# A change to a kernel

A Trainium2 kernel in Tile for eight cores. Each change is traced through the code before it is run; then its result is given, and at the end why.

## The inputs

From the reference program:

~~~python
D_MODEL = 1024
BATCH = 1
SEQ = 1024
DEPTH = 1
GRID_W = 64
NA_WIDTH = D_MODEL // 2
NA_HEADS = 8
NA_HEAD_DIM = NA_WIDTH // NA_HEADS
WIN_ROWS_MAX = 8
WIN_COLS = 16
POOL_WIDTH = D_MODEL - NA_WIDTH
POOL_WINDOWS = (2, 4, 8, 16)
POOL_GROUPS = len(POOL_WINDOWS)
POOL_GROUP_DIM = POOL_WIDTH // POOL_GROUPS
MIX_WIDTH = NA_WIDTH + POOL_WIDTH
IN_WIDTH = 3 * NA_WIDTH + POOL_WIDTH
D_FF = -(-8 * D_MODEL // (3 * 256)) * 256
EPS = 1e-6
kernel_name = "hybrid_neighbourhood_attn_multiscale_pool_block"
_drawn_inputs = setup_float32
def setup_float32(seed: int = 0) -> dict:
    key = jax.random.key(0)
    ks = jax.random.split(key, 14)
    f32 = jnp.float32
    nrm = lambda k, shape, fan_in: jax.random.normal(k, shape, f32) * fan_in ** -0.5
    gain = lambda k, shape: 1.0 + 0.02 * jax.random.normal(k, shape, f32)
    return {
        "x": jax.random.normal(ks[0], (BATCH, SEQ, D_MODEL), f32),
        "norm1_g": gain(ks[1], (DEPTH, D_MODEL)),
        "w_in": nrm(ks[2], (DEPTH, D_MODEL, IN_WIDTH), D_MODEL),
        "q_norm_g": gain(ks[3], (DEPTH, NA_HEAD_DIM)),
        "k_norm_g": gain(ks[4], (DEPTH, NA_HEAD_DIM)),
        "rpb": 0.1 * jax.random.normal(ks[5], (DEPTH, NA_HEADS, 2 * WIN_ROWS_MAX - 1, 2 * WIN_COLS - 1), f32),
        "w_pool": nrm(ks[6], (DEPTH, POOL_GROUPS, POOL_GROUP_DIM, POOL_GROUP_DIM), POOL_GROUP_DIM),
        "pool_scale": gain(ks[7], (DEPTH, POOL_WIDTH)),
        "w_out": nrm(ks[8], (DEPTH, MIX_WIDTH, D_MODEL), MIX_WIDTH),
        "norm2_g": gain(ks[9], (DEPTH, D_MODEL)),
        "w_gate": nrm(ks[10], (DEPTH, D_MODEL, D_FF), D_MODEL),
        "w_up": nrm(ks[11], (DEPTH, D_MODEL, D_FF), D_MODEL),
        "w_down": nrm(ks[12], (DEPTH, D_FF, D_MODEL), D_FF),
    }
def setup_float32(seed=0):
    import zlib
    import numpy as np
    out = dict(_drawn_inputs(seed))
    spreads = {}
    factors = {'norm1_g': 4.401,
     'q_norm_g': 8.0,
     'k_norm_g': 8.0,
     'rpb': 17.868,
     'pool_scale': 4.978,
     'norm2_g': 12.57}
    for name, (base, spread) in spreads.items():
        noise = np.random.default_rng([zlib.crc32(name.encode()), seed]).standard_normal(out[name].shape)
        drawn = base * np.exp(spread * noise) if base else spread * noise
        out[name] = __import__('jax').numpy.asarray(drawn.astype(out[name].dtype))
    for name, factor in factors.items():
        out[name] = (out[name] * factor).astype(out[name].dtype)
    return out
def setup_inputs():
    return {k: jnp.asarray(v).astype(jnp.bfloat16) for k, v in setup_float32(0).items()}
~~~

## The kernel

This version passes the check below. Lines that stand in the diff are not repeated here, as marked.

~~~python
import numpy as np
import ml_dtypes
from concourse import mybir
import concourse.bass as bass
from concourse.libnrt import PhysicalAddress, get_dma_mask_from_physical, logical_to_physical_core_id
BF = mybir.dt.bfloat16
F32 = mybir.dt.float32
ALU = mybir.AluOpType
ACTF = mybir.ActivationFunctionType
POOL_ENG = mybir.EngineType.Pool
# ... lines 11 to 16 stand in the diff
G4 = ("core_a", "core_b")
def input_shard_spec():
    return {
        "rpb": (None, G4, None, None),
        "w_pool": (None, G4, None, None),
        "pool_scale": (None, G4),
        "w_gate": (None, None, "hbm"),
        "w_up": (None, None, "hbm"),
        "w_down": (None, "hbm", None),
    }
def _slot_block(s, k):
    if s == 0:
        return (7, 0, 1, 2, 3, 4)[k]
    return (0, 7, 6, 5, 4, 3)[k]
def _tokens(b):
    r = np.arange(16)[:, None]
    i = np.arange(8)[None, :]
    return (r * 64 + 8 * b + i).reshape(-1)
def _tables():
    t = np.arange(1024)
    row_start = np.clip(np.arange(16) - 4, 0, 8)
    col_start = np.clip(np.arange(64) - 8, 0, 48)
    r, c = t // 64, t % 64
    rv = (r[None, :] >= row_start[r][:, None]) & (r[None, :] < row_start[r][:, None] + 8)
    cv = (c[None, :] >= col_start[c][:, None]) & (c[None, :] < col_start[c][:, None] + 16)
    mask = np.where(rv & cv, 0.0, BIG)
    out = np.zeros((8, 128, 1408), np.float32)
    for g, w in enumerate((2, 4, 8, 16)):
        lo, hi = np.clip(t - w // 2, 0, 1024), np.clip(t + w // 2, 0, 1024)
        band = ((t[:, None] >= lo[None, :]) & (t[:, None] < hi[None, :])) / (hi - lo)[None, :]
        band = band - np.eye(1024)
        for s in range(2):
            tok = [_tokens(_slot_block(s, k)) for k in range(6)]
            sub = lambda a, b: band[np.ix_(tok[a], tok[b])]
            mats = [sub(0, 1), sub(1, 1), sub(2, 1), sub(1, 2), sub(2, 2), sub(3, 2)]
            for j in (2, 3, 4):
                assert np.array_equal(sub(j - 1, j), mats[3])
                assert np.array_equal(sub(j, j), mats[4])
                assert np.array_equal(sub(j + 1, j), mats[5])
            msk = lambda a, b: mask[np.ix_(tok[b], tok[a])]
            inner = [msk(1, 2), msk(2, 2), msk(3, 2)]
            for j in (2, 3, 4):
                for d in range(3):
                    assert np.array_equal(msk(j - 1 + d, j), inner[d])
            edge = [msk(1, 1), msk(2, 1)]
            out[2 * g + s] = np.concatenate(mats + inner + edge, axis=1)
    return out.astype(ml_dtypes.bfloat16)
def kernel(tc, ins, outs):
    nc = tc.nc
    out = outs[0]
    x = ins["x"][0]
    tab_d = nc.inline_tensor(_tables(), name="tables")
    def partner_send(cc, dst, src, sem):
        for arm in tc.SwitchCoreId([POOL_ENG], n=128):
            pa = PhysicalAddress.from_phys(logical_to_physical_core_id(arm.logical ^ 1), node_id=arm.node_id_4)
            cc.remote_dma(dst, src, remote_sem=sem, pid=pa.pnc, routing_id=pa.rid, dma_engine_mask=0xFFFF)
    with (
        tc.sbuf_pool(name="const", bufs=1) as cp,
        tc.sbuf_pool(name="work", bufs=2) as wk,
        tc.psum_pool(name="big", bufs=3) as pbig,
        tc.psum_pool(name="tr", bufs=2) as ptr,
        tc.psum_pool(name="mid", bufs=1) as pmid,
        tc.psum_pool(name="xo", bufs=2) as pxo,
    ):
        pid = nc.sync.partition_id()
# ... lines 82 to 89 stand in the diff
                                base=0, pattern=[[-1, 128]], channel_multiplier=1)
        mhalf = cp.tile([128, 8], F32, name="mhalf")
        nc.vector.memset(mhalf[:], -0.5)
        gains = cp.tile([16, 128], BF, name="gains")
        nc.scalar.dma_start(out=gains[0:8, :], in_=ins["norm1_g"][0].rearrange("(c p) -> c p", p=128))
        nc.scalar.dma_start(out=gains[8:16, :], in_=ins["norm2_g"][0].rearrange("(c p) -> c p", p=128))
        gains3 = cp.tile([3, 128], BF, name="gains3")
        for n, name in enumerate(("q_norm_g", "k_norm_g")):
            nc.scalar.dma_start(out=gains3[n:n + 1, :].rearrange("o (t d) -> o t d", t=2),
                                in_=ins[name][0:1].unsqueeze(1).to_broadcast([1, 2, 64]))
        nc.scalar.dma_start(out=gains3[2:3, :], in_=ins["pool_scale"][0:1])
        wpool = cp.tile([128, 128], BF, name="wpool")
        zn = cp.tile([120, 2, 24], BF, name="zn")
        rpb = ins["rpb"][0]
        for h in range(2):
            win_ap = rpb[h]
            src = bass.AP(tensor=win_ap.tensor, offset=win_ap.offset, ap=[[1, 8], [31, 15], [1, 24]])
            nc.gpsimd.dma_start(out=zn[:, h, :], in_=src)
        nc.gpsimd.dma_start(out=wpool[:], in_=ins["w_pool"][0, 0])
        xv = x.rearrange("(r b i) d -> r b i d", r=16, b=8)
        wv = ins["w_in"][0].rearrange("(c p) (f g n) -> p f c g n", p=128, f=4, g=4)
        xs = cp.tile([128, 4, 1024], BF, name="xs")
        win = cp.tile([128, 4, 8, 128], BF, name="win")
        tab = cp.tile([128, 1408], BF, name="tab")
        xres = cp.tile([128, 1024], BF, name="xres")
        def load_x(j):
            blk = nc.s_assert_within((j - 1) + hlf * (9 - 2 * j), 0, 7)
# ... lines 117 to 131 stand in the diff
            if len(chain) >= DEPTH:
                tc.add_manual_dep(one, chain[-DEPTH].name, SYNC)
            chain.append(one)
        prefetch(xres[:], x[bass.ds(pid * 128, 128)])
        wout = cp.tile([128, 8, 1024], BF, name="wout")
        wo_d = ins["w_out"][0].rearrange("(c p) d -> p c d", p=128)
        for c in (4, 5, 6, 7, 0, 1, 2, 3):
            prefetch(wout[:, c], wo_d[:, c])
        wg = cp.tile([128, 8, 1408], BF, name="wg")
        wu = cp.tile([128, 8, 1408], BF, name="wu")
        wd = cp.tile([128, 11, 1024], BF, name="wd")
        wg_d = ins["w_gate"][0].rearrange("(c p) f -> p c f", p=128)
        wu_d = ins["w_up"][0].rearrange("(c p) f -> p c f", p=128)
        wd_d = ins["w_down"][0].rearrange("(c p) d -> p c d", p=128)
        for a, b in ((0, 512), (512, 1024), (1024, 1408)):
            for c in range(0, 8, 2):
                prefetch(wg[:, c:c + 2, a:b], wg_d[:, c:c + 2, a:b])
                prefetch(wu[:, c:c + 2, a:b], wu_d[:, c:c + 2, a:b])
        for c in range(11):
            prefetch(wd[:, c], wd_d[:, c])
        gath = [cp.tile([128, 8, w], BF, name=f"gath{n}") for n, w in enumerate(PIECES)]
        sel = cp.tile([120, 31, 8], BF, name="sel")
# ... lines 154 to 170 stand in the diff
        gqk = cp.tile([128, 4], F32, name="gqk")
        zs = cp.tile([120, 2, 24], BF, name="zs")
        bint = cp.tile([128, 2, 384], BF, name="bint")
        bedge = cp.tile([128, 2, 256], BF, name="bedge")
        sndp = cp.tile([128, 8, 64], BF, name="sndp")
        rcvp = cp.tile([128, 8, 64], BF, name="rcvp")
        snda = cp.tile([128, 8, 64], BF, name="snda")
# ... lines 178 to 194 stand in the diff
            nc.vector.tensor_scalar(msx[:, 0, sl], ssx[:, sl], EPS, None, op0=ALU.add)
            nc.vector.tensor_scalar(msx[:, 1, sl], ssx[:, sl], EPS, EPS, op0=ALU.add, op1=ALU.mult)
# ... lines 197 to 212 stand in the diff
        def norm_apply(ps, rs):
            nb = wk.tile([128, 256], BF, name="nb")
            nc.vector.tensor_tensor(heads(nb[:]), heads(ps[:]), pairs(rs[:]).unsqueeze(3).to_broadcast([128, 2, 2, 64]), op=ALU.mult)
            return nb
        def norm_turn(nb):
            tp = ptr.tile([128, 8, 128], BF, name="tr")
# ... lines 219 to 310 stand in the diff
                    nc.tensor.matmul(bv[:, :, kr, :], lhsT=sel[:, 15 - kr:31 - kr].rearrange("p a b -> p (a b)"),
# ... lines 312 to 334 stand in the diff
            nc.vector.tensor_tensor_reduce(sb[:, 0:nk], sp[:, 0:nk], bias, op0=ALU.add, op1=ALU.min,
                                           scale=1.0, scalar=3e38, accum_out=mn[:])
            pb = wk.tile([128, 384], BF, name="pb")
            nc.scalar.activation(pb[:, 0:nk], sb[:, 0:nk], ACTF.Exp, scale=-1.0, bias=mn[:])
            st[u] = (keys, pb)
        def turn(u):
            keys, pb = st[u]
            nk = len(keys)
            tp = ptr.tile([128, 8, 128], BF, name="tr")
# ... lines 344 to 477 stand in the diff
                gus[f] = pbig.tile([128, 2, 2, 128], F32, name="big")
            gu = gus[f]
# ... lines 480 to 496 stand in the diff
        pso = cp.tile([128, 1024], BF, name="pso")
        psr = cp.tile([128, 1024], BF, name="psr")
        for n in range(2):
            dp = pbig.tile([128, 512], F32, name="big")
            for f in range(11):
                nc.tensor.matmul(dp[:], lhsT=act[:, f, 1], rhs=wd[:, f, n * 512:(n + 1) * 512], start=(f == 0), stop=(f == 10))
            nc.scalar.copy(pso[:, n * 512:(n + 1) * 512], dp[:])
        with tc.collective(replica_groups=GROUPS, stream="c5", shared_outs=[psr[:]], sems=1) as cc:
# ... lines 505 to 521 stand in the diff
                    node = arm.node_id_4
                    mine = arm.logical % 8
                    home = logical_to_physical_core_id(arm.logical - mine)
                    me = logical_to_physical_core_id(arm.logical)
                    pa = PhysicalAddress.from_phys(home, node_id=node)
                    mask = get_dma_mask_from_physical(me, home)
                    if mine:
                        cc.remote_dma(every[:, mine], every[:, 0], remote_sem=sem, pid=pa.pnc, routing_id=pa.rid, dma_engine_mask=mask)
                    else:
                        cc.wait_entry_barrier(synchronizes=[])
                        total = sum(bin(get_dma_mask_from_physical(logical_to_physical_core_id(arm.logical + r), home)).count("1")
                                    for r in range(1, 8))
                        cc.wait_inc(sem, total, acquire=[every[:, 1:8]])
            nc.sync.dma_start(out=odst[:, :, cs], in_=every[:])
~~~

## The check

Each version is built for the chip and then run in the instruction-level simulator with its race detector on. The run must end, and the outputs must be finite and agree with the reference within bounds. A version can fail by a data race, a semaphore race, a deadlock, NaN or inf, wrong values, a read of memory that it has not written, or a refusal by the build. The simulator fills memory that was never written with NaN and refuses most reads of bytes that still belong to an earlier tile. Tile gives a tile its slot at its first write; tiles of one tag take their slots in the order in which the code first writes them, while other ready work may be reordered; a deadlock over slots is found when the kernel is built.

## Change 1, to the kernel above

~~~diff
--- before.py
+++ after.py
@@ -11,6 +11,7 @@
 GROUPS = [list(range(8))]
 EPS = 1e-6
 DEPTH = 2
+ON_DVE = (2, 6)
 PIECES = (256, 256, 256, 256)
 SYNC = mybir.DependencyInfo(mybir.DependencyClass.Sync, mybir.DependencyReason.DATA)
 BIG = 1e30
@@ -82,8 +83,10 @@
         grp = nc.s_assert_within(pid >> 1, 0, 3)
         hlf = pid & 1
         vpid = nc.vector.partition_id()
-        vh = nc.s_assert_within((vpid & 1) * 16, 0, 16)
-        vn = nc.s_assert_within(((vpid + 1) & 1) * 16, 0, 16)
+        one = vpid & 1
+        vh = nc.s_assert_within(one * 16, 0, 16)
+        vn = nc.s_assert_within(16 - one * 16, 0, 16)
+        jpos = {j: nc.s_assert_within((j - 1) + one * (5 - 2 * j), 0, 3) for j in (1, 2, 3, 4)}
         ident = cp.tile([128, 128], BF, name="ident")
         nc.gpsimd.memset(ident[:], 1.0)
         nc.gpsimd.affine_select(out=ident[:], in_=ident[:], compare_op=ALU.is_equal, fill=0.0,
@@ -117,15 +120,17 @@
             nc.sync.dma_start(out=xs[:, j - 1], in_=xv[:, bass.ds(blk, 1)])
         def load_w(f):
             nc.sync.dma_start(out=win[:, f], in_=wv[:, f, :, bass.ds(grp, 1), :])
+        tab_row = tab_d[bass.ds(pid, 1)]
+        load_x(1)
+        load_x(2)
+        load_w(1)
+        load_w(0)
+        load_x(3)
+        nc.sync.dma_start(out=tab[:, 768:1408], in_=tab_row[:, :, 768:1408])
+        load_w(2)
         load_x(4)
-        load_w(1)
-        load_x(1)
-        load_w(2)
         load_w(3)
-        load_x(2)
-        load_x(3)
-        load_w(0)
-        nc.sync.dma_start(out=tab[:], in_=tab_d[bass.ds(pid, 1)])
+        nc.sync.dma_start(out=tab[:, 0:768], in_=tab_row[:, :, 0:768])
         chain = []
         def prefetch(out_ap, in_ap):
             one = nc.sync.dma_start(out=out_ap, in_=in_ap).ins
@@ -154,17 +159,23 @@
         nc.gpsimd.memset(sel[:], -1.0)
         nc.gpsimd.affine_select(out=sel[:], in_=sel[:], compare_op=ALU.is_equal, fill=0.0, base=-127,
                                 pattern=[[1, 31], [15, 8]], channel_multiplier=1)
-        act1 = cp.tile([128, 4 * 128 + 130 + 4 * 128 + 3 * 130], BF, name="act1")
-        V = {4: act1[:, 512:642], **{j: act1[:, 1154 + 130 * (j - 1):1154 + 130 * j] for j in (1, 2, 3)}}
-        U = {j: act1[:, 642 + 128 * n:642 + 128 * (n + 1)] for n, j in enumerate((4, 1, 2, 3))}
-        for j in (1, 2, 3, 4):
-            nc.gpsimd.memset(V[j].rearrange("p (h d) -> p h d", h=2)[:, :, 64:65], 1.0)
-        exs = act1[:, 384:898]
-        exr = cp.tile([128, 514], BF, name="exr")
+        perm = cp.tile([128, 128], BF, name="perm")
+        permf = cp.tile([128, 128], F32, name="permf")
+        swap = lambda t: t.rearrange("p (r s c) -> p s r c", r=2, s=2)
+        nc.gpsimd.tensor_copy(swap(perm[:]), ident[:].rearrange("p (s r c) -> p s r c", r=2, s=2))
+        nc.gpsimd.tensor_copy(permf[:], perm[:])
+        ones = cp.tile([128, 64], BF, name="ones")
+        nc.gpsimd.memset(ones[:], 1.0)
+        onesf = cp.tile([128, 128], F32, name="onesf")
+        nc.gpsimd.memset(onesf[:], 1.0)
+        act1 = cp.tile([128, 12, 128], BF, name="act1")
+        kT = {j: act1[:, j - 1] for j in (1, 2, 3, 4)}
+        V = {4: act1[:, 4], 1: act1[:, 9], 2: act1[:, 10], 3: act1[:, 11]}
+        U = {4: act1[:, 5], 1: act1[:, 6], 2: act1[:, 7], 3: act1[:, 8]}
+        exs = act1[:, 3:7]
+        exr = cp.tile([128, 4, 128], BF, name="exr")
         qT = cp.tile([128, 4, 128], BF, name="qT")
         xT = cp.tile([128, 4, 8, 128], BF, name="xT")
-        order = (4, 1, 2, 3)
-        pos = {j: n for n, j in enumerate(order)}
         msx = cp.tile([128, 3, 4], F32, name="msx")
         ssx = cp.tile([128, 4], F32, name="ssx")
         gT = cp.tile([128, 16], F32, name="gT")
@@ -178,17 +189,17 @@
         rcva = cp.tile([128, 8, 64], BF, name="rcva")
         h2o = cp.tile([128, 8, 128], BF, name="h2o")
         h2r = cp.tile([128, 8, 128], BF, name="h2r")
-        x1 = cp.tile([128, 1024], F32, name="x1")
+        def half(pool, name):
+            return pool.tile([128, 256], F32, name=name)
         def x_stats(j):
             junk = wk.tile([128, 1024], BF, name="junk")
-            nc.scalar.activation(junk[:], xs[:, j - 1], ACTF.Square, scale=1.0 / 32, accum_out=ssx[:, pos[j]:pos[j] + 1])
+            nc.scalar.activation(junk[:], xs[:, j - 1], ACTF.Square, scale=1.0 / 32, accum_out=ssx[:, j - 1:j])
         def x_turn(j):
-            n = pos[j]
             tp = ptr.tile([128, 8, 128], BF, name="tr")
             for c in range(8):
                 nc.tensor.transpose(tp[:, c], xs[:, j - 1, c * 128:(c + 1) * 128], ident[:])
             for c in (0, 4):
-                nc.vector.tensor_tensor(xT[:, n, c:c + 4], tp[:, c:c + 4],
+                nc.vector.tensor_tensor(xT[:, j - 1, c:c + 4], tp[:, c:c + 4],
                                         gT[:, c:c + 4].unsqueeze(2).to_broadcast([128, 4, 128]), op=ALU.mult)
         def x_scale(n):
             sl = slice(n, n + 2)
@@ -197,16 +208,16 @@
             nc.gpsimd.tensor_tensor(msx[:, 2, sl], msx[:, 0, sl], mhalf[:, 0:2], op=ALU.pow)
         def proj(o, f, j):
             for c in range(8):
-                nc.tensor.matmul(o, lhsT=xT[:, pos[j], c], rhs=win[:, f, c], start=(c == 0), stop=(c == 7))
+                nc.tensor.matmul(o, lhsT=xT[:, j - 1, c], rhs=win[:, f, c], start=(c == 0), stop=(c == 7))
         heads = lambda t: t.rearrange("p (n h d) -> p n h d", n=2, h=2)
         pairs = lambda t: t.rearrange("p (n h) -> p n h", n=2)
-        def norm_stats(ps, sl):
+        def norm_stats(ps, n):
             jk = wk.tile([128, 256], BF, name="jk")
             nc.scalar.activation(jk[:], ps[:], ACTF.Square, scale=0.125)
             ss = wk.tile([128, 4], F32, name="ss")
             nc.vector.tensor_reduce(ss[:], jk[:].rearrange("p (a d) -> p a d", d=64), axis=mybir.AxisListType.X, op=ALU.add)
             rr = wk.tile([128, 4], F32, name="rr")
-            nc.vector.tensor_tensor(pairs(rr[:]), pairs(ss[:]), msx[:, 1, sl].unsqueeze(2).to_broadcast([128, 2, 2]), op=ALU.add)
+            nc.vector.tensor_tensor(pairs(rr[:]), pairs(ss[:]), msx[:, 1, n:n + 2].unsqueeze(2).to_broadcast([128, 2, 2]), op=ALU.add)
             rs = wk.tile([128, 4], F32, name="rs")
             nc.gpsimd.tensor_tensor(rs[:], rr[:], mhalf[:, 0:4], op=ALU.pow)
             return rs
@@ -219,92 +230,19 @@
             for n in range(2):
                 nc.tensor.transpose(tp[:, n], nb[:, n * 128:(n + 1) * 128], ident[:])
             return tp
-        def put_v(j, ps):
-            n = pos[j]
-            nc.scalar.activation(V[j].rearrange("p (h d) -> p h d", h=2)[:, :, 0:64], ps.rearrange("p (h d) -> p h d", h=2),
-                                 ACTF.Copy, scale=msx[:, 2, n:n + 1])
-        def put_u(j, ps):
-            n = pos[j]
-            nc.scalar.activation(U[j], ps, ACTF.Copy, scale=msx[:, 2, n:n + 1])
+        def values_of(dst, f, j0, j1):
+            ps = half(pxo, "xo")
+            for n, j in enumerate((j0, j1)):
+                proj(ps[:, 128 * n:128 * n + 128], f, j)
+            for n, j in enumerate((j0, j1)):
+                nc.scalar.activation(dst[j], ps[:, 128 * n:128 * n + 128], ACTF.Copy, scale=msx[:, 2, j - 1:j])
         def spin(n):
             junk = pmid.tile([128, 512], F32, name="mid")
             for _ in range(n):
                 nc.tensor.matmul(junk[:, 0:128], lhsT=ident[:], rhs=ident[:], start=True, stop=True)
-        manual = tc.manual_schedule(engines={mybir.EngineType.PE, mybir.EngineType.DVE, mybir.EngineType.Activation})
-        manual.__enter__()
-        gps = pmid.tile([128, 20], BF, name="mid")
-        nc.tensor.transpose(gps[:, 0:16], gains[:], ident[0:16, 0:16])
-        nc.vector.tensor_copy(gT[:], gps[:, 0:16])
-        x_stats(4)
-        x_turn(4)
-        spin(10)
-        x_stats(1)
-        x_turn(1)
-        x_scale(0)
-        kA = pbig.tile([128, 256], F32, name="big")
-        proj(kA[:, 0:128], 1, 4)
-        proj(kA[:, 128:256], 1, 1)
-        rsA = norm_stats(kA, slice(0, 2))
-        nc.vector.tensor_copy(zs[:, :, 8:16], zn[:, :, 8:16])
-        nc.vector.tensor_copy(zs[:, :, 0:8], zn[:, :, bass.ds(vh, 8)])
-        nc.vector.tensor_copy(zs[:, :, 16:24], zn[:, :, bass.ds(vn, 8)])
-        vu = pbig.tile([128, 2, 2, 128], F32, name="big")
-        proj(vu[:, 0, 0], 2, 4)
-        proj(vu[:, 0, 1], 2, 1)
-        put_v(4, vu[:, 0, 0])
-        put_v(1, vu[:, 0, 1])
-        nbA = norm_apply(kA, rsA)
-        proj(vu[:, 1, 0], 3, 4)
-        proj(vu[:, 1, 1], 3, 1)
-        tp = norm_turn(nbA)
-        put_u(4, vu[:, 1, 0])
-        put_u(1, vu[:, 1, 1])
-        nc.vector.tensor_copy(act1[:, 384:512], tp[:, 0])
-        nc.vector.tensor_copy(act1[:, 0:128], tp[:, 1])
-        with tc.collective(replica_groups=GROUPS, stream="c1", shared_outs=[exr[:]], sems=1) as cc:
-            (sem,) = cc.sems
-            partner_send(cc, exr[:], exs, sem)
-            cc.wait_inc(sem, 16, acquire=[exr[:]])
-        x_turn(2)
-        x_stats(2)
-        x_turn(3)
-        x_stats(3)
-        x_scale(2)
-        kB = pbig.tile([128, 256], F32, name="big")
-        proj(kB[:, 0:128], 1, 2)
-        proj(kB[:, 128:256], 1, 3)
-        rsB = norm_stats(kB, slice(2, 4))
-        qa = pbig.tile([128, 256], F32, name="big")
-        proj(qa[:, 0:128], 0, 1)
-        proj(qa[:, 128:256], 0, 2)
-        rqa = norm_stats(qa, slice(1, 3))
-        gps = pmid.tile([128, 4], BF, name="mid")
-        nc.tensor.transpose(gps[:, 0:3], gains3[:], ident[0:3, 0:3])
-        nc.vector.tensor_copy(gqk[:, 0:3], gps[:, 0:3])
-        nc.vector.scalar_tensor_tensor(gqk[:, 3:4], gqk[:, 0:1], -0.125, gqk[:, 1:2], op0=ALU.mult, op1=ALU.mult)
-        pscale = gqk[:, 2:3]
-        nbB = norm_apply(kB, rsB)
-        vu = pbig.tile([128, 2, 2, 128], F32, name="big")
-        proj(vu[:, 0, 0], 2, 2)
-        proj(vu[:, 0, 1], 2, 3)
-        put_v(2, vu[:, 0, 0])
-        put_v(3, vu[:, 0, 1])
-        tp = norm_turn(nbB)
-        nc.vector.tensor_copy(act1[:, 128:384], tp[:, 0:2].rearrange("p a b -> p (a b)"))
-        proj(vu[:, 1, 0], 3, 2)
-        proj(vu[:, 1, 1], 3, 3)
-        nqa = norm_apply(qa, rqa)
-        put_u(2, vu[:, 1, 0])
-        put_u(3, vu[:, 1, 1])
-        qb = pbig.tile([128, 256], F32, name="big")
-        proj(qb[:, 0:128], 0, 4)
-        proj(qb[:, 128:256], 0, 3)
-        rqb = norm_stats(qb, slice(0, 4, 3))
-        tp = norm_turn(nqa)
-        nc.vector.tensor_scalar(qT[:, 1:3], tp[:, 0:2], gqk[:, 3:4], None, op0=ALU.mult)
-        for h in range(2):
+        def biases(h):
             for dst, m0, o0, no in ((bedge, 1152, 1, 2), (bint, 768, 0, 3)):
-                bp = pxo.tile([128, 512], F32, name="xo")
+                bp = pbig.tile([128, 512], F32, name="big")
                 bv = bp[:, 0:128 * no].rearrange("p (o k i) -> p o k i", o=no, k=16)
                 nc.tensor.matmul(bp[:, 0:128 * no], lhsT=ident[:], rhs=tab[:, m0:m0 + 128 * no], start=True, stop=False)
                 for kr in range(16):
@@ -312,23 +250,23 @@
                                      rhs=zs[:, h, 8 * o0:8 * o0 + 8 * no].rearrange("p (o i) -> p o i", o=no),
                                      start=False, stop=(kr == 15))
                 nc.scalar.copy(dst[:, h], bp[:, 0:128 * no])
-        nqb = norm_apply(qb, rqb)
-        tp = norm_turn(nqb)
-        nc.vector.tensor_scalar(qT[:, 0:4:3], tp[:, 0:2], gqk[:, 3:4], None, op0=ALU.mult)
-        vsrc = {5: exr[:, 128:258], **V}
+        vsrc = {5: exr[:, 1], **V}
         units = [(j, h) for j in (1, 2, 3, 4) for h in range(2)]
         st = {}
         def scores(u):
             j, h = units[u]
             keys = [1, 2] if j == 1 else [j - 1, j, j + 1]
-            nk = len(keys) * 128
             hp = slice(64 * h, 64 * h + 64)
             sp = pbig.tile([128, 512], F32, name="big")
             own = [k for k in keys if k < 5]
-            nc.tensor.matmul(sp[:, 0:len(own) * 128], lhsT=qT[hp, pos[j]],
-                             rhs=act1[hp, 128 * (own[0] - 1):128 * own[-1]], start=True, stop=True)
+            nc.tensor.matmul(sp[:, 0:len(own) * 128], lhsT=qT[hp, j - 1], rhs=act1[hp, own[0] - 1:own[-1]], start=True, stop=True)
             if 5 in keys:
-                nc.tensor.matmul(sp[:, 256:384], lhsT=qT[hp, pos[j]], rhs=exr[hp, 0:128], start=True, stop=True)
+                nc.tensor.matmul(sp[:, 256:384], lhsT=qT[hp, j - 1], rhs=exr[hp, 0], start=True, stop=True)
+            st[u] = (keys, sp)
+        def softmax(u):
+            j, h = units[u]
+            keys, sp = st[u]
+            nk = len(keys) * 128
             sb = wk.tile([128, 384], F32, name="sb")
             mn = wk.tile([128, 1], F32, name="mn")
             bias = bedge[:, h] if j == 1 else bint[:, h]
@@ -344,134 +282,188 @@
             for n in range(nk):
                 nc.tensor.transpose(tp[:, n], pb[:, n * 128:(n + 1) * 128], ident[:])
             pt = wk.tile([128, 3, 128], BF, name="pt")
-            if u in (2, 6):
+            if u in ON_DVE:
                 nc.vector.tensor_copy(pt[:, 0:nk], tp[:, 0:nk])
             else:
                 nc.scalar.copy(pt[:, 0:nk], tp[:, 0:nk])
             st[u] = (keys, pt)
+        def place(t, j):
+            return t[:].rearrange("p s (r j i) -> p (s r) j i", r=2, j=4)[:, :, bass.ds(jpos[j], 1), :]
         def values(u):
             j, h = units[u]
             keys, pt = st[u]
+            hp = slice(64 * h, 64 * h + 64)
             if h == 0:
                 st[j, "o"] = pmid.tile([128, 512], F32, name="mid")
             ops = st[j, "o"]
-            for n, key in enumerate(keys):
-                nc.tensor.matmul(ops[:, 65 * h:65 * h + 65], lhsT=pt[:, n], rhs=vsrc[key][:, 65 * h:65 * h + 65],
-                                 start=(n == 0), stop=(n == len(keys) - 1))
+            for k, w in ((0, None), (1, ones)):
+                for n, key in enumerate(keys):
+                    nc.tensor.matmul(ops[hp, 128 * k:128 * k + 128], lhsT=(w[:] if k else vsrc[key][:, hp]), rhs=pt[:, n],
+                                     start=(n == 0), stop=(n == len(keys) - 1))
             if h:
-                ov = ops[:, 0:130].rearrange("p (h d) -> p h d", h=2)
-                rinv = wk.tile([128, 2], F32, name="rinv")
-                nc.vector.reciprocal(rinv[:].unsqueeze(2), ov[:, :, 64:65])
-                on = wk.tile([128, 128], BF, name="on")
-                nc.vector.tensor_tensor(on[:].rearrange("p (h d) -> p h d", h=2), ov[:, :, 0:64],
-                                        rinv[:].unsqueeze(2).to_broadcast([128, 2, 64]), op=ALU.mult)
-                st[j, "on"] = on
-        def place(t, j0, nj):
-            return t[:].rearrange("p s (r j i) -> p j (s r) i", r=2, j=4)[:, j0:j0 + nj]
-        def finish(j):
-            tp = ptr.tile([128, 8, 128], BF, name="tr")
-            nc.tensor.transpose(tp[:, 0], st[j, "on"][:], ident[:])
-            nc.vector.tensor_copy(place(snda, j - 1, 1), tp[:, 0:1].rearrange("p j (a i) -> p j a i", i=8))
+                iv = wk.tile([128, 128], F32, name="iv")
+                nc.vector.reciprocal(iv[:], ops[:, 128:256])
+                w4 = lambda t: t.rearrange("p (a b i) -> p a b i", b=1, i=8)
+                nc.vector.tensor_tensor(place(snda, j), w4(ops[:, 0:128]), w4(iv[:]), op=ALU.mult)
         def pool():
-            usrc = {0: exr[:, 386:514], 5: exr[:, 258:386], **U}
-            dps = pxo.tile([128, 512], F32, name="xo")
-            for j in (1, 2, 3, 4):
-                m = 0 if j == 1 else 3
-                for n, (src, mm) in enumerate(((j - 1, m), (j, m + 1), (j + 1, m + 2))):
-                    nc.tensor.matmul(dps[:, (j - 1) * 128:j * 128], lhsT=usrc[src], rhs=tab[:, mm * 128:(mm + 1) * 128],
-                                     start=(n == 0), stop=(n == 2))
+            usrc = {0: exr[:, 3], 5: exr[:, 2], **U}
             dT = cp.tile([128, 512], BF, name="dT")
-            nc.vector.tensor_copy(dT[:, 0:256], dps[:, 0:256])
-            nc.scalar.copy(dT[:, 256:512], dps[:, 256:512])
+            for n, js in enumerate(((1, 2), (3, 4))):
+                dps = half(pxo, "xo")
+                for i, j in enumerate(js):
+                    m = 0 if j == 1 else 3
+                    for k, (src, mm) in enumerate(((j - 1, m), (j, m + 1), (j + 1, m + 2))):
+                        nc.tensor.matmul(dps[:, i * 128:i * 128 + 128], lhsT=usrc[src], rhs=tab[:, mm * 128:(mm + 1) * 128],
+                                         start=(k == 0), stop=(k == 2))
+                (nc.scalar.copy if n else nc.vector.tensor_copy)(dT[:, 256 * n:256 * n + 256], dps[:])
             st["dT"] = dT
         def pool2():
-            yps = pxo.tile([128, 512], F32, name="xo")
-            nc.tensor.matmul(yps[:], lhsT=wpool[:], rhs=st["dT"][:], start=True, stop=True)
-            yv = yps[:].rearrange("p (j a i) -> p j a i", j=4, i=8)
-            nc.vector.tensor_scalar(place(sndp, 0, 2), yv[:, 0:2], pscale, None, op0=ALU.mult)
-            nc.scalar.activation(place(sndp, 2, 2), yv[:, 2:4], ACTF.Copy, scale=pscale)
+            for n in range(2):
+                yps = half(pxo, "xo")
+                nc.tensor.matmul(yps[:], lhsT=wpool[:], rhs=st["dT"][:, 256 * n:256 * n + 256], start=True, stop=True)
+                for i in range(2):
+                    nc.vector.tensor_scalar(place(sndp, 2 * n + i + 1),
+                                            yps[:, i * 128:i * 128 + 128].rearrange("p (a b i) -> p a b i", b=1, i=8),
+                                            gqk[:, 2:3], None, op0=ALU.mult)
             with tc.collective(replica_groups=GROUPS, stream="c2", shared_outs=[rcvp[:]], sems=1) as cc:
                 (sem,) = cc.sems
                 cc.remote_dma_broadcast_einops(rcvp[:], sndp[:], remote_sem=sem, rearrange="R p S f -> S p R f")
                 cc.wait_inc(sem, 16, acquire=[rcvp[:]])
-        def permute(eng, name, src):
-            dst = cp.tile([128, 4, 128], BF, name=name)
-            dv = dst[:].rearrange("p g (r s c) -> p g r s c", r=2, s=2)
-            sv = src[:].rearrange("p (g s) (r c) -> p g r s c", s=2, r=2)
-            eng.tensor_copy(dv[:, :, :, 0], sv[:, :, :, 0])
-            d1 = dv[:, :, :, 1].rearrange("p g r (j i) -> p g r j i", i=8)
-            s1 = sv[:, :, :, 1].rearrange("p g r (j i) -> p g r j i", i=8)
-            for j in range(4):
-                eng.tensor_copy(d1[:, :, :, j], s1[:, :, :, 3 - j])
-            return dst
         xo = []
         def out_start():
-            xo.extend(pxo.tile([128, 512], F32, name="xo") for _ in range(2))
-            for n in range(2):
-                nc.tensor.matmul(xo[n][:], lhsT=ident[:], rhs=xres[:, n * 512:(n + 1) * 512], start=True, stop=False)
-        def out_proj(l, c0, n, gs, last=False):
-            for g in gs:
-                nc.tensor.matmul(xo[n][:], lhsT=l[:, g], rhs=wout[:, c0 + g, n * 512:(n + 1) * 512], start=False,
-                                 stop=last and g == 3)
-        for t in range(11):
-            if t < 8:
-                scores(t)
-            if 0 <= t - 1 < 8:
-                turn(t - 1)
-            if t == 1:
-                pool()
-            if t == 2:
-                pool2()
-            if 0 <= t - 2 < 8:
-                values(t - 2)
-            if t == 5:
-                out_start()
-            if t == 7:
-                lp = permute(nc.gpsimd, "lp", rcvp)
-            if 0 <= t - 3 < 8 and units[t - 3][1]:
-                finish(units[t - 3][0])
-            if t in (8, 9):
-                out_proj(lp, 4, t - 8, range(4))
+            xo.extend(half(p, n) for p, n in ((pxo, "xo"), (pxo, "xo"), (pbig, "big"), (pbig, "big")))
+            for c in range(8):
+                nc.tensor.matmul(xo[c // 2][:, 128 * (c & 1):128 * (c & 1) + 128], lhsT=xres[:, c * 128:(c + 1) * 128], rhs=perm[:],
+                                 start=(c & 1 == 0), stop=False)
+        def out_proj(rcv, w0, c, last):
+            for g in range(4):
+                nc.tensor.matmul(xo[c // 2][:, 128 * (c & 1):128 * (c & 1) + 128], lhsT=wout[:, w0 + g, c * 128:(c + 1) * 128],
+                                 rhs=rcv[:, 2 * g:2 * g + 2, :], start=False, stop=last and bool(c & 1) and g == 3)
+        manual = tc.manual_schedule(engines={mybir.EngineType.PE, mybir.EngineType.DVE, mybir.EngineType.Activation})
+        manual.__enter__()
+        gps = pmid.tile([128, 20], BF, name="mid")
+        nc.tensor.transpose(gps[:, 0:16], gains[:], ident[0:16, 0:16])
+        nc.vector.tensor_copy(gT[:], gps[:, 0:16])
+        spin(10)
+        x_stats(1)
+        x_turn(1)
+        x_stats(2)
+        x_turn(2)
+        x_scale(0)
+        nc.vector.tensor_copy(zs[:, :, 8:16], zn[:, :, 8:16])
+        nc.vector.tensor_copy(zs[:, :, 0:8], zn[:, :, bass.ds(vh, 8)])
+        nc.vector.tensor_copy(zs[:, :, 16:24], zn[:, :, bass.ds(vn, 8)])
+        gps = pmid.tile([128, 4], BF, name="mid")
+        nc.tensor.transpose(gps[:, 0:3], gains3[:], ident[0:3, 0:3])
+        nc.vector.tensor_copy(gqk[:, 0:3], gps[:, 0:3])
+        nc.vector.scalar_tensor_tensor(gqk[:, 3:4], gqk[:, 0:1], -0.125, gqk[:, 1:2], op0=ALU.mult, op1=ALU.mult)
+        spin(8)
+        kA = half(pbig, "big")
+        proj(kA[:, 0:128], 1, 1)
+        proj(kA[:, 128:256], 1, 2)
+        rkA = norm_stats(kA, 0)
+        qA = half(pbig, "big")
+        proj(qA[:, 0:128], 0, 1)
+        proj(qA[:, 128:256], 0, 2)
+        rqA = norm_stats(qA, 0)
+        x_stats(3)
+        x_turn(3)
+        nkA = norm_apply(kA, rkA)
+        values_of(V, 2, 1, 2)
+        tp = norm_turn(nkA)
+        nc.vector.tensor_copy(act1[:, 0:2], tp[:, 0:2])
+        biases(0)
+        nqA = norm_apply(qA, rqA)
+        tp = norm_turn(nqA)
+        nc.vector.tensor_scalar(qT[:, 0:2], tp[:, 0:2], gqk[:, 3:4], None, op0=ALU.mult)
+        biases(1)
+        x_stats(4)
+        x_turn(4)
+        x_scale(2)
+        scores(0)
+        kB = half(pmid, "mid")
+        proj(kB[:, 0:128], 1, 3)
+        proj(kB[:, 128:256], 1, 4)
+        softmax(0)
+        scores(1)
+        rkB = norm_stats(kB, 2)
+        softmax(1)
+        qB = half(pxo, "xo")
+        proj(qB[:, 0:128], 0, 3)
+        proj(qB[:, 128:256], 0, 4)
+        turn(0)
+        rqB = norm_stats(qB, 2)
+        values_of(V, 2, 3, 4)
+        nkB = norm_apply(kB, rkB)
+        turn(1)
+        tp = norm_turn(nkB)
+        nc.vector.tensor_copy(act1[:, 2:4], tp[:, 0:2])
+        scores(2)
+        softmax(2)
+        values_of(U, 3, 4, 1)
+        with tc.collective(replica_groups=GROUPS, stream="c1", shared_outs=[exr[:]], sems=1) as cc:
+            (sem,) = cc.sems
+            partner_send(cc, exr[:], exs, sem)
+            cc.wait_inc(sem, 16, acquire=[exr[:]])
+        scores(3)
+        values(0)
+        nqB = norm_apply(qB, rqB)
+        softmax(3)
+        values_of(U, 3, 2, 3)
+        values(1)
+        turn(2)
+        tp = norm_turn(nqB)
+        nc.vector.tensor_scalar(qT[:, 2:4], tp[:, 0:2], gqk[:, 3:4], None, op0=ALU.mult)
+        scores(4)
+        turn(3)
+        softmax(4)
+        values(2)
+        scores(5)
+        softmax(5)
+        values(3)
+        turn(4)
+        pool()
+        scores(6)
+        softmax(6)
+        turn(5)
+        values(4)
+        pool2()
+        scores(7)
+        softmax(7)
+        values(5)
+        turn(6)
+        out_start()
+        turn(7)
+        values(6)
+        values(7)
         with tc.collective(replica_groups=GROUPS, stream="c3", shared_outs=[rcva[:]], sems=1) as cc:
             (sem,) = cc.sems
             cc.remote_dma_broadcast_einops(rcva[:], snda[:], remote_sem=sem, rearrange="R p S f -> S p R f")
             cc.wait_inc(sem, 16, acquire=[rcva[:]])
-        spin(24)
-        la = permute(nc.vector, "la", rcva)
-        out_proj(la, 0, 0, range(4), True)
-        out_proj(la, 0, 1, range(4), True)
-        junk = wk.tile([128, 1024], BF, name="junk")
-        ss2 = cp.tile([128, 2], F32, name="ss2")
-        nc.scalar.activation(junk[:, 0:512], xo[0][:], ACTF.Square, scale=1.0 / 32, accum_out=ss2[:, 0:1])
-        nc.scalar.activation(junk[:, 512:1024], xo[1][:], ACTF.Square, scale=1.0 / 32, accum_out=ss2[:, 1:2])
-        ms2 = cp.tile([128, 1], F32, name="ms2")
-        nc.vector.tensor_scalar(ms2[:], ss2[:, 0:1], ss2[:, 1:2], EPS, op0=ALU.add, op1=ALU.add)
-        rs2 = cp.tile([128, 1], F32, name="rs2")
-        nc.gpsimd.tensor_tensor(rs2[:], ms2[:], mhalf[:, 0:1], op=ALU.pow)
-        h2 = cp.tile([128, 1024], BF, name="h2")
-        spin(20)
-        nc.vector.tensor_scalar(h2[:, 0:512], xo[0][:], rs2[:], None, op0=ALU.mult)
-        nc.scalar.activation(h2[:, 512:1024], xo[1][:], ACTF.Copy, scale=rs2[:])
-        for c0, c1 in ((0, 5), (5, 8)):
-            tp = ptr.tile([128, 8, 128], BF, name="tr")
-            for c in range(c0, c1):
-                nc.tensor.transpose(tp[:, c], h2[:, c * 128:(c + 1) * 128], ident[:])
-            if c0:
-                for c in range(c0, c1):
-                    nc.scalar.activation(h2o[:, c], tp[:, c], ACTF.Copy, scale=gT[:, 8 + c:9 + c])
-            else:
-                nc.vector.tensor_tensor(h2o[:, c0:c1], tp[:, c0:c1],
-                                        gT[:, 8 + c0:8 + c1].unsqueeze(2).to_broadcast([128, c1 - c0, 128]), op=ALU.mult)
-        warm = cp.tile([128, 1], F32, name="warm")
-        nc.scalar.activation(warm[:], rs2[:], ACTF.Silu)
-        for n in range(2):
-            nc.vector.tensor_copy(x1[:, n * 512:(n + 1) * 512], xo[n][:])
+        for c in range(8):
+            out_proj(rcvp, 4, c, False)
+        spin(10)
+        sq = cp.tile([128, 8, 128], BF, name="sq")
+        x1 = cp.tile([128, 8, 128], BF, name="x1")
+        for m in range(4):
+            for c in (2 * m, 2 * m + 1):
+                out_proj(rcva, 0, c, True)
+            xm = xo[m][:].rearrange("p (c t) -> p c t", c=2)
+            nc.vector.tensor_tensor(h2o[:, 2 * m:2 * m + 2], xm, gT[:, 8 + 2 * m:10 + 2 * m].unsqueeze(2).to_broadcast([128, 2, 128]),
+                                    op=ALU.mult)
+            nc.scalar.activation(sq[:, 2 * m:2 * m + 2], xm, ACTF.Square)
+            for c in (0, 1):
+                nc.scalar.copy(x1[:, 2 * m + c].rearrange("p (r s c) -> p s r c", r=2, s=2),
+                               xo[m][:, 128 * c:128 * c + 128].rearrange("p (s r c) -> p s r c", r=2, s=2))
         manual.__exit__(None, None, None)
         with tc.collective(replica_groups=GROUPS, stream="c4", shared_outs=[h2r[:]], sems=1) as cc:
             (sem,) = cc.sems
             partner_send(cc, h2r[:], h2o[:], sem)
             cc.wait_inc(sem, 16, acquire=[h2r[:]])
         act = cp.tile([128, 11, 2, 128], BF, name="act")
+        rs2 = cp.tile([128, 1], F32, name="rs2")
+        rs2r = cp.tile([128, 1], F32, name="rs2r")
+        row = cp.tile([128, 2, 128], F32, name="row")
         gus = {}
         def gate_up(f, t):
             if t == 0:
@@ -480,17 +472,47 @@
             fs = slice(f * 128, (f + 1) * 128)
             for a, w in enumerate((wg, wu)):
                 for c in range(8):
-                    nc.tensor.matmul(gu[:, a, t], lhsT=w[:, c, fs], rhs=(h2o, h2r)[t][:, c], start=(c == 0), stop=(c == 7))
-        gate_up(0, 0)
-        gate_up(1, 0)
-        for f in range(11):
-            if f > 1:
-                gate_up(f, 0)
-            gate_up(f, 1)
-            gu = gus[f]
-            sg = wk.tile([128, 256], BF, name="sg")
-            nc.scalar.activation(sg[:], gu[:, 0].rearrange("p a b -> p (a b)"), ACTF.Silu)
-            nc.vector.tensor_tensor(act[:, f].rearrange("p a b -> p (a b)"), gu[:, 1].rearrange("p a b -> p (a b)"), sg[:], op=ALU.mult)
+                    nc.tensor.matmul(gu[:, a, t], lhsT=w[:, c, fs],
+                                     rhs=(h2o, h2r)[t][:, c].rearrange("p (s r c) -> p r s c", s=2, r=2),
+                                     start=(c == 0), stop=(c == 7))
+        def spread(t, col):
+            diag = wk.tile([128, 128], F32, name="diag")
+            nc.vector.tensor_scalar(diag[:], permf[:], col, None, op0=ALU.mult)
+            ps = pmid.tile([128, 128], F32, name="mid")
+            nc.tensor.matmul(ps[:], lhsT=onesf[:], rhs=diag[:], start=True, stop=True)
+            nc.vector.tensor_copy(row[:, t], ps[:])
+        with tc.manual_schedule(engines={mybir.EngineType.PE}):
+            gate_up(0, 0)
+            ps = pmid.tile([128, 1], F32, name="mid")
+            for c in range(8):
+                nc.tensor.matmul(ps[:], lhsT=sq[:, c], rhs=ones[:, 0:1], start=(c == 0), stop=(c == 7))
+            ms2 = cp.tile([128, 1], F32, name="ms2")
+            nc.vector.tensor_scalar(ms2[:], ps[:], 1.0 / 1024, EPS, op0=ALU.mult, op1=ALU.add)
+            nc.gpsimd.tensor_tensor(rs2[:], ms2[:], mhalf[:, 0:1], op=ALU.pow)
+            with tc.collective(replica_groups=GROUPS, stream="c6", shared_outs=[rs2r[:]], sems=1) as cc:
+                (sem,) = cc.sems
+                partner_send(cc, rs2r[:], rs2[:], sem)
+                cc.wait_inc(sem, 16, acquire=[rs2r[:]])
+            gate_up(1, 0)
+            gate_up(0, 1)
+            spread(0, rs2[:])
+            gate_up(1, 1)
+            gate_up(2, 0)
+            spread(1, rs2r[:])
+            for f in range(11):
+                if f > 1:
+                    if f > 2:
+                        gate_up(f, 0)
+                    gate_up(f, 1)
+                gu = gus[f]
+                flat = lambda t: t.rearrange("p a b -> p (a b)")
+                gs = wk.tile([128, 256], F32, name="gs")
+                nc.vector.tensor_tensor(gs[:], flat(gu[:, 0]), flat(row[:]), op=ALU.mult)
+                sg = wk.tile([128, 256], BF, name="sg")
+                nc.scalar.activation(sg[:], gs[:], ACTF.Silu)
+                us = wk.tile([128, 256], F32, name="us")
+                nc.vector.tensor_tensor(us[:], flat(gu[:, 1]), flat(row[:]), op=ALU.mult)
+                nc.vector.tensor_tensor(flat(act[:, f]), us[:], sg[:], op=ALU.mult)
         for t in gath:
             w = t.shape[-1]
             nc.gpsimd.tensor_copy(t[:], act[:, 0:2].rearrange("p a b c -> p (a b c)")[:, 0:w].unsqueeze(1).to_broadcast([128, 8, w]))
@@ -505,17 +527,18 @@
             (sem,) = cc.sems
             partner_send(cc, psr[:], pso[:], sem)
             cc.wait_inc(sem, 16, acquire=[psr[:]])
-        nc.vector.tensor_tensor(x1[:], x1[:], psr[:], op=ALU.add)
         odst = out[0].rearrange("(r p) d -> p r d", p=128)
         col = 0
         for n, w in enumerate(PIECES):
             dp = pbig.tile([128, 512], F32, name="big")
             cs = slice(col, col + w)
             col += w
+            for k in range(w // 128):
+                nc.tensor.matmul(dp[:, 128 * k:128 * k + 128], lhsT=x1[:, cs.start // 128 + k], rhs=ident[:], start=(k == 0), stop=False)
             for f in range(11):
-                nc.tensor.matmul(dp[:, 0:w], lhsT=act[:, f, 0], rhs=wd[:, f, cs], start=(f == 0), stop=(f == 10))
+                nc.tensor.matmul(dp[:, 0:w], lhsT=act[:, f, 0], rhs=wd[:, f, cs], start=False, stop=(f == 10))
             every = gath[n]
-            nc.vector.tensor_tensor(every[:, 0], dp[:, 0:w], x1[:, cs], op=ALU.add)
+            nc.vector.tensor_tensor(every[:, 0], dp[:, 0:w], psr[:, cs], op=ALU.add)
             with tc.collective(replica_groups=GROUPS, stream=f"fin{n}", shared_outs=[every[:, 1:8]], sems=1) as cc:
                 (sem,) = cc.sems
                 for arm in tc.SwitchCoreId([POOL_ENG], n=128):
~~~

### Trace

1. Hunks in order.
   - `ON_DVE`, `jpos` and new forms of `vh`/`vn`.
   - Load order; `tab` loaded in two pieces.
   - `perm`, `permf`, `ones`, `onesf`; `act1` as 12 blocks of 128; `exr` as 4 blocks.
   - `x1` moved; `half()` added; `pos` replaced by `j-1`.
   - `values_of`, `biases` (now tag "big"), and `scores` split from `softmax`.
   - `values` now transposed, writing `snda` directly; `pool` and `pool2` in halves.
   - `out_start`/`out_proj` now produce [d, token] in four banks.
   - A flat manual schedule; norm 2 applied after gate/up; new collective c6; `x1` added through the PE.

2. Indices. For `one`=0, `jpos` is j-1 = 0,1,2,3. For `one`=1 it is 4-j = 3,2,1,0. `_slot_block(1, j)` = 8-j, so block 7 sits at position 3 of its half: equal. `vn` = 16 - 16·one equals the old form. The local `one` inside `prefetch` shadows nothing that is read later.

3. Are exchanged blocks right? `exs = act1[:, 3:7]` is kT4, V4, U4, U1. The receiver reads `exr[hp, 0]` as keys, `exr[:, 1]` as values, `usrc = {0: exr[:, 3], 5: exr[:, 2]}`. Slot 0 on half 0 is block 7, the partner's slot 1 (U1); slot 5 is block 4, the partner's slot 4. All four are written before c1: `act1[:, 2:4]` after `norm_turn(nkB)`, V4 by `values_of(V, 2, 3, 4)`, U4 and U1 by `values_of(U, 3, 4, 1)`. Later writes go to blocks 7 and 8, outside 3:7.

4. First reads. `scores(0)` needs qT[0] and act1[0:2], written before it. `scores(2)` (j=2) needs act1[0:3], and `act1[:, 2:4]` is written just before. `scores(4)` needs qT[2], written by `qT[:, 2:4]` just before. `softmax(0)` needs `bedge`, and `softmax(2)` needs `bint`; `biases(0)` and `biases(1)` precede both. msx columns 2:4 come from `x_scale(2)` before `norm_stats(kB, 2)`. The bias tables read `tab` from 768 upward, the first piece; `pool` reads below 768, the second.

5. PSUM slots: big 3 + tr 2 + mid 1 + xo 2 = 8 banks. Does tag "mid" lock up? Its order begins gps, spin, gps, spin, kB, values(0). kB's last reader, `norm_apply(kB, rkB)`, precedes values(0) in code order and needs only earlier PE work. Tag "xo": V12, qB, V34, U41, U23. At U41, qB is live and V34 is released by ACT copies issued earlier; U23 comes after `norm_apply(qB, rqB)`. No cycle.

6. Tag "big": kA, qA, then biases. `norm_apply(kA)` precedes `biases(0)`, so its second tile has a slot; `norm_apply(qA)` precedes `biases(1)`. At `out_start` two big slots are needed; sp6 and sp7 are read by softmaxes already issued. Then `gate_up(0, 0)` takes the third slot, `gate_up(1, 0)` and `gate_up(2, 0)` the slots of xo[2] and xo[3], whose readers precede. f=3 needs gus[0], read at f=0. Last trip f=10 takes f=7's slot. Closed.

7. Work tags of two buffers. `pb`: softmax 0,1, turn 0,1, softmax 2,3, turn 2,3, softmax 4,5, turn 4, softmax 6, turn 5, softmax 7; never three live. `pt`: turn(2) follows values(1), turn(4) follows values(3), turn(6) follows values(5); two at most.

8. `values`. lhsT is [128 keys, 64], rhs `pt[:, n]` [128 keys, 128 queries], out `ops[hp, 0:128]`; the second group puts the denominator at columns 128:256. The second group's start clears bits of a finished group, not data, as the Trainium skill's PSUM page says. Head 1 uses the other two quadrants. The DVE product has one PSUM input (`ops`) and one SBUF input (`iv`), which is legal. `place` yields [128, 16, 1, 8] and `w4` the same; all `place` writers are on VectorE, where `vpid` lives. Eight rows × four jpos fill every byte of `snda` and `sndp`.

9. Token order. `rcv[:, 2g:2g+2, :]` streams (s, r, c), so xo columns are (s r c). `perm` swaps two bits of size 2, an involution, so `xres` times `perm` lands in that order whichever direction is meant. `x1` is rewritten to (r s c). `gate_up` reads `(s r c) -> p r s c`, natural order. `rs2` is per (s r c) token on partitions; `onesf` times `permf`·col gives natural columns in `row`. The partner's `rs2r` has the same layout. All agree.

10. Accumulation in xo. Even c starts the bank, odd c has `start=False`: does odd c add to stale data? The even start has cleared the whole bank's bits on all quadrants, so odd columns overwrite; manual PE order keeps this. The later `out_proj` calls never start. In the final `dp`, k=0 starts, k=1 overwrites its 128 columns, and f=0..10 add over all 256. Only k=0 before k=1 lacks an overlap of bytes; PE is not manual there, but both write one bank of one tile, where two TensorE instructions keep queue order. The f matmuls overlap both.

11. Arithmetic. `sq` sums over 1024 channels, scaled 1/1024 plus EPS, power -0.5; scaling by `row` after the gate and up matmuls equals scaling h2 first. `x1` becomes bf16, a small rounding. The `psr` add uses one PSUM and one SBUF input.

12. Collectives. c6 sends `rs2` and waits on its own semaphore. Pool: c4 send, c4 wait, pow, c6 send, c6 wait. Both partners send before waiting, so no ring forms. `gate_up(0, 1)` needs only c4; `spread(1, rs2r[:])` has `acquire=[rs2r[:]]`. Nothing local writes `rs2r`. Removing `lp`, `la` removes copies, and the PE reads `rcvp`, `rcva` under their acquires.

13. Same bank, two engines: DVE and ACT both read xo[m]. Tile serialises same-bank accesses of two engines; PE is then in xo[m+1], another bank.

14. Space: large weights and `gath` about 100 KiB, everything else under 90 KiB; growth is about 4 KiB against roughly 208 KiB usable. GpSimd's new copies and memsets are all SBUF. fp32 matmuls with `onesf` and `diag` have both operands fp32.

15. Weighing. No fault was found. The riskiest points are the negative multiplier in `jpos` for j=3,4, 2-D outputs fed by 3-D moving operands, and the clear-bit overwrite of odd columns; the last closes with `start=(c & 1 == 0)`. The first two rest on builder behaviour not printed. Forecast: it should pass.

Verdict before the run: it passes the check (chance of passing: 76 in 100).

### Result

The version passed the check.

## Why change 1 passed

A near version deadlocked:

~~~text
concourse.bass_interp.DeadlockException: Deadlock detected!
Tile mid_284 (needed by I-285, InstMatmult from kernel.py::242) is waiting for a slot of tag 'mid' (without tag= or offset=, a tile's tag is its name) of pool 'mid' (bufs=1); all of that tag's slots are held by mid_282.
If the tiles on a line above must be live at the same time, raise bufs= for their tag or give some of them another tag.
Core 0, ins I-286, InstMatmult from kernel.py::242 deadlocked waiting for instruction I-285, InstMatmult from kernel.py::242 to start in instruction I-286
[cut]
~~~

From that version to this one:

~~~diff
--- before.py
+++ after.py
@@ -335,9 +335,9 @@
             for c in range(8):
                 nc.tensor.matmul(xo[c // 2][:, 128 * (c & 1):128 * (c & 1) + 128], lhsT=xres[:, c * 128:(c + 1) * 128], rhs=perm[:],
-                                 start=True, stop=False)
+                                 start=(c & 1 == 0), stop=False)
         def out_proj(rcv, w0, c, last):
             for g in range(4):
                 nc.tensor.matmul(xo[c // 2][:, 128 * (c & 1):128 * (c & 1) + 128], lhsT=wout[:, w0 + g, c * 128:(c + 1) * 128],
-                                 rhs=rcv[:, 2 * g:2 * g + 2, :], start=False, stop=last and g == 3)
+                                 rhs=rcv[:, 2 * g:2 * g + 2, :], start=False, stop=last and bool(c & 1) and g == 3)
         manual = tc.manual_schedule(engines={mybir.EngineType.PE, mybir.EngineType.DVE, mybir.EngineType.Activation})
         manual.__enter__()
@@ -356,4 +356,6 @@
         gps = pmid.tile([128, 4], BF, name="mid")
         nc.tensor.transpose(gps[:, 0:3], gains3[:], ident[0:3, 0:3])
+        nc.vector.tensor_copy(gqk[:, 0:3], gps[:, 0:3])
+        nc.vector.scalar_tensor_tensor(gqk[:, 3:4], gqk[:, 0:1], -0.125, gqk[:, 1:2], op0=ALU.mult, op1=ALU.mult)
         spin(8)
         kA = half(pbig, "big")
@@ -361,6 +363,4 @@
         proj(kA[:, 128:256], 1, 2)
         rkA = norm_stats(kA, 0)
-        nc.vector.tensor_copy(gqk[:, 0:3], gps[:, 0:3])
-        nc.vector.scalar_tensor_tensor(gqk[:, 3:4], gqk[:, 0:1], -0.125, gqk[:, 1:2], op0=ALU.mult, op1=ALU.mult)
         qA = half(pbig, "big")
         proj(qA[:, 0:128], 0, 1)
@@ -535,5 +535,5 @@
             col += w
             for k in range(w // 128):
-                nc.tensor.matmul(dp[:, 128 * k:128 * k + 128], lhsT=x1[:, cs.start // 128 + k], rhs=ident[:], start=True, stop=False)
+                nc.tensor.matmul(dp[:, 128 * k:128 * k + 128], lhsT=x1[:, cs.start // 128 + k], rhs=ident[:], start=(k == 0), stop=False)
             for f in range(11):
                 nc.tensor.matmul(dp[:, 0:w], lhsT=act[:, f, 0], rhs=wd[:, f, cs], start=False, stop=(f == 10))
~~~

The place most easily broken was the single slot of PSUM tag `mid`. Under `manual_schedule` the PE, DVE and Activation run in code order. The second `gps` (transpose of `gains3`) fills that slot, and `spin(8)` takes it next, so `gps` must be released before the PE can start the spin. Its readers are `nc.vector.tensor_copy(gqk[:, 0:3], gps[:, 0:3])` and nothing else. In the passing version that copy stands before `spin(8)`, and before it on VectorE is only work that needs no later PE result.

In the near version the copy stood after `rkA = norm_stats(kA, 0)`. That call's `tensor_reduce` waits for the Square of `kA`, which waits for `proj(kA...)`, which the PE issues after the spin. The spin waited for the copy: a ring. The message fits: a matmul waits for a slot of tag `mid`, held by `mid_282`. Line 242 is the matmul inside `spin`, so `mid_284` is a spin's `junk`; `spin(8)` is the only spin whose hand-over the diff changes, so `mid_282` is the second `gps`.

The same edit also changes `start=True` to `start=(c & 1 == 0)` and `start=(k == 0)`. By the PSUM page, a second first-matmul in the same bank and quadrants clears the other group's bits, so the even-`c` half of each `xo` bank and the first 128 columns of `dp` would lose their seed. The deadlock came first, so that is not run.

On a chip. No chip run of this version is shown, and a pass in the simulator leaves that open.

The trace in hindsight. The forecast was right, but step 5 missed the riskiest place. It lists "gps, spin, gps, spin, kB, values(0)" and then tests only kB; the deciding hand-over is the second gps to `spin(8)`, closed by the `gqk` copy placed before it.

Step 6 holds: big is taken by xo[2], xo[3], f=0, 1, 2, so f=1 and f=2 take the xo slots and f=3 takes gus[0]'s. Its order for sp6 and sp7 holds too.

Step 8's "Eight rows" is a miscount: each `place` call covers 16 rows of 8 elements, and four of them still fill the buffer. Step 12 is false where it puts the c4 and c6 waits on Pool. `cc.wait_inc` as written here only declares the count and holds no engine; later accesses to `h2r` and `rs2r` wait. The absence of a ring does not rest on Pool sending before it waits.

Step 10 closed the bank-clear risk correctly. Step 14's sizes were estimates: wg, wu, wd and wout alone are 83,968 bytes, `gath` 16,384, together 98 KiB. The pass settles step 15's doubts on `jpos` and operand shapes in the checker.

To carry over. When a manual schedule reuses a one-slot PSUM tag, check for each hand-over that the old tile's last reader stands, on its own engine, before anything that needs PE work issued after the new tile's first write. Where several groups open at once seed one bank and quadrant, check that only the first matmul there starts.
